# A change to a kernel

A Trainium2 kernel in Tile for eight cores. Each change is traced through the code before it is run; then its result is given, and at the end why.

## The inputs

From the reference program:

~~~python
D_MODEL = 1024
BATCH = 1
SEQ = 1024
DEPTH = 1
DEC_BATCH = 1
DEC_SEQ = 512
PAST_LEN = 128
N_HEADS_M = 4
DH_M = 256
W_M = N_HEADS_M * DH_M
CHUNK = 64
N_HEADS_A = 16
N_KV_A = 4
GROUP_A = N_HEADS_A // N_KV_A
DH_A = 64
W_A = N_HEADS_A * DH_A
Q_BLOCK = 128
GRID_W = 64
AXIS_DIM = DH_A // 2
ROPE_THETA = 10000.0
EPS = 1e-6
SPLIT_SIZES = (W_M, W_M, W_M, W_M, W_M, 4 * N_HEADS_M,
               W_A, N_KV_A * DH_A, N_KV_A * DH_A, W_A, D_MODEL, D_MODEL)
N_IN_COLS = sum(SPLIT_SIZES)
kernel_name = "hybrid_mlstm_gqa_axial_encoder"
_drawn_inputs = setup_float32
def setup_float32(seed: int = 0) -> dict:
    key = jax.random.key(0)
    ks = jax.random.split(key, 14)
    nrm = jax.random.normal
    x_prompt = nrm(ks[0], (BATCH, SEQ, D_MODEL), jnp.float32)
    x_sample = nrm(ks[1], (DEC_BATCH, DEC_SEQ, D_MODEL), jnp.float32)
    w_in = nrm(ks[2], (DEPTH, D_MODEL, N_IN_COLS), jnp.float32) * D_MODEL ** -0.5
    ib = 0.1 * nrm(ks[3], (DEPTH, 2, 1, N_HEADS_M), jnp.float32)
    fb = jnp.linspace(3.0, 6.0, N_HEADS_M, dtype=jnp.float32) + 0.1 * nrm(ks[4], (DEPTH, 2, 1, N_HEADS_M), jnp.float32)
    b_if = jnp.concatenate([ib, fb], axis=2)
    norm_pre = 1.0 + 0.05 * nrm(ks[5], (DEPTH, D_MODEL), jnp.float32)
    q_gain = 1.0 + 0.05 * nrm(ks[6], (DEPTH, DH_A), jnp.float32)
    k_gain = 1.0 + 0.05 * nrm(ks[7], (DEPTH, DH_A), jnp.float32)
    w_mo = nrm(ks[8], (DEPTH, W_M, D_MODEL), jnp.float32) * W_M ** -0.5
    w_ao = nrm(ks[9], (DEPTH, W_A, D_MODEL), jnp.float32) * W_A ** -0.5
    w_out = nrm(ks[10], (DEPTH, D_MODEL, D_MODEL), jnp.float32) * D_MODEL ** -0.5
    norm_final = 1.0 + 0.05 * nrm(ks[11], (D_MODEL,), jnp.float32)
    return {"x_prompt": x_prompt, "x_sample": x_sample, "w_in": w_in, "b_if": b_if,
            "norm_pre": norm_pre, "q_gain": q_gain, "k_gain": k_gain, "w_mo": w_mo,
            "w_ao": w_ao, "w_out": w_out, "norm_final": norm_final}
def setup_float32(seed=0):
    import zlib
    import numpy as np
    out = dict(_drawn_inputs(seed))
    spreads = {}
    factors = {'q_gain': 8.0, 'k_gain': 8.0, 'w_ao': 2.946}
    for name, (base, spread) in spreads.items():
        noise = np.random.default_rng([zlib.crc32(name.encode()), seed]).standard_normal(out[name].shape)
        drawn = base * np.exp(spread * noise) if base else spread * noise
        out[name] = __import__('jax').numpy.asarray(drawn.astype(out[name].dtype))
    for name, factor in factors.items():
        out[name] = (out[name] * factor).astype(out[name].dtype)
    return out
def setup_inputs():
    return {k: jnp.asarray(v).astype(jnp.bfloat16) for k, v in setup_float32(0).items()}
~~~

## The kernel

This version passes the check below. Parts that the changes do not touch are left out, as marked.

~~~python
import functools
import numpy as np
from concourse import mybir, bass
from concourse.libnrt import (
    TRN2_NUM_CORES_PER_NODE as NODE,
    PhysicalAddress,
    get_dma_mask_from_physical,
    logical_to_physical_core_id,
)
from concourse.kernels.custom_comms.operand import DstId, remote_transfer
BF = mybir.dt.bfloat16
F16 = mybir.dt.float16
F32 = mybir.dt.float32
I32 = mybir.dt.int32
A = mybir.ActivationFunctionType
ALU = mybir.AluOpType
AX = mybir.AxisListType
POOL = mybir.EngineType.Pool
EPS = 1e-6
D = 1024
KT = 8
def input_shard_spec():
    head = ("core_b", "hbm")
    return {
        "x_prompt": (None, "core_a", None),
        "x_sample": (None, "core_a", None),
        "b_if": (None, None, None, head),
        "w_mo": (None, None, head),
        "w_ao": (None, None, head),
    }
@functools.cache
def _phys(par):
    return [logical_to_physical_core_id(l, par, trn_type="TRN2") for l in range(NODE)]
def _targets(arm, ranks, per):
    lg = arm.logical
# ... lines 36 to 38 left out
    taken, out = 0, {}
    for d in sorted(ranks, key=lambda d: avail[d].bit_count()):
        e = [i for i in range(15, -1, -1) if (avail[d] & ~taken) >> i & 1][:per]
        assert len(e) == per
# ... lines 43 to 72 left out
PIECES = ((512, 256, 4), (0, 256, 0), (256, 256, 2))
class Kernel:
    def __init__(self, tc, ins, outs):
        self.tc, self.nc, self.ins, self.outs = tc, tc.nc, ins, outs
    def rsqrt16(self, pool, v, n, tag):
        V = self.nc.vector
        y = pool.tile([128, n], F32, name=tag + "_y")
        z = pool.tile([128, n], F32, name=tag + "_z")
        w = pool.tile([128, n], F32, name=tag + "_w")
        t = pool.tile([128, n], F32, name=tag + "_t")
        i = pool.tile([128, n], I32, name=tag + "_i")
        V.tensor_single_scalar(i[:], v.bitcast(I32), 1, op=ALU.arith_shift_right)
        V.tensor_scalar(y[:].bitcast(I32), i[:], -1.0, float(0x5F3759DF), op0=ALU.mult, op1=ALU.add)
        for src, dst, c in ((y, z, 3.0), (z, w, 12.0)):
            if n == 1:
                V.scalar_tensor_tensor(t[:], src[:], src[:], v, op0=ALU.mult, op1=ALU.mult)
            else:
                V.tensor_tensor(t[:], src[:], src[:], op=ALU.mult)
                V.tensor_tensor(t[:], t[:], v, op=ALU.mult)
            V.scalar_tensor_tensor(dst[:], t[:], c, src[:], op0=ALU.subtract, op1=ALU.mult)
        return w
    def rpow(self, pool, ss, tag):
        G = self.nc.gpsimd
        v = pool.tile([128, 1], F32, name=tag + "_v")
        r = pool.tile([128, 1], F32, name=tag + "_r")
        G.tensor_scalar(v[:], ss, EPS, None, op0=ALU.add)
        G.tensor_tensor(r[:], v[:], self.mhalf[:], op=ALU.pow)
        return r
    def run(self):
        tc, nc, ins, outs = self.tc, self.nc, self.ins, self.outs
        V, S, G, T = nc.vector, nc.scalar, nc.gpsimd, nc.tensor
        rope, cst, sel, hfv = _tables()
# ... lines 105 to 107 left out
        hot_d = nc.inline_tensor(np.ascontiguousarray(np.broadcast_to(np.tile(np.eye(4, dtype=np.float32), (1, 4))[:, None], (4, 128, 16))), name="hot_tab")
        hfv_d = nc.inline_tensor(hfv, name="hfv_tab")
        fin = nc.dram_tensor("fin_buf", [1536, D], BF)
        with (
            tc.sbuf_pool(name="const", bufs=1) as P,
            tc.sbuf_pool(name="wts", bufs=3) as WT,
            tc.sbuf_pool(name="work", bufs=2) as W,
            tc.psum_pool(name="pst", bufs=2) as PB,
            tc.psum_pool(name="pmm", bufs=2) as PM,
            tc.psum_pool(name="pacc", bufs=1) as PA,
            tc.tile_pool(name="dram", bufs=1, space=bass.MemoryType.DRAM) as DP,
        ):
            def psum(shape, dt=F32):
                return PM.tile(shape, dt, name="mm", tag="mm")
            def pmx():
                return PB.tile([128, 512], F32, name="pmx", tag="pmx")
            def pst():
                return PB.tile([128, 512], F32, name="pst", tag="pst")
            def acc(shape, dt=F32):
                return PA.tile(shape, dt, name="acc", tag="acc")
            def gt(shape, dt=F32):
                return PA.tile(shape, dt, name="gt", tag="gt")
            def pre(i, shape, dt=F32):
                return PB.tile(shape, dt, name="pre", tag=("pst", "pmx")[i % 2])
            ld = nc.sync.dma_start
            self.mhalf = P.tile([128, 1], F32, name="mhalf")
            G.memset(self.mhalf[:], -0.5)
            warm = P.tile([128, 1], F32, name="warm")
            S.activation(warm[:], self.mhalf[:], A.Exp)
            x_sb = [W.tile([128, D], BF, name="x_sb", tag="k2", bufs=6) for _ in range(6)]
            def ldx(t):
                src = ins["x_prompt"][0, t * 128:(t + 1) * 128, :] if t < 4 else ins["x_sample"][0, (t - 4) * 128:(t - 3) * 128, :]
                ld(out=x_sb[t][:], in_=src)
            id16 = P.tile([128, 128], F16, name="id16")
            g8 = P.tile([8, 128], BF, name="g8")
            ldx(0)
            ld(out=id16[:], in_=id16_d[:, :])
            ld(out=g8[:], in_=ins["norm_pre"][0].rearrange("(k p) -> k p", p=128))
            ldx(1)
            pid = nc.sync.partition_id()
            h = nc.sync.snap(pid % 4)
            hf = nc.sync.snap(pid // 4)
            w_in = ins["w_in"][0].rearrange("(kt p) n -> p kt n", p=128)
            def wtile(name):
                return WT.tile([128, KT, 512], BF, name=name, tag="w")
            wA, wV, wkq, wC, wG = (wtile(n) for n in ("wA", "wV", "wkq", "wC", "wG"))
            wk, wq = wkq[:, :, 0:256], wkq[:, :, 256:512]
            ld(out=wA[:, :, 0:256], in_=w_in[:, :, bass.ds(h * 256 + 5136, 256)])
            ld(out=wA[:, :, 256:320], in_=w_in[:, :, bass.ds(h * 64 + 6160, 64)])
            ldx(2)
            ld(out=wA[:, :, 320:384], in_=w_in[:, :, bass.ds(h * 64 + 6416, 64)])
            ld(out=wA[:, :, 384:400], in_=w_in[:, :, 5120:5136])
            gains = P.tile([128, 2, 64], BF, name="gains")
            ld(out=gains[:, 0], in_=ins["q_gain"][0].partition_broadcast(128))
            ld(out=gains[:, 1], in_=ins["k_gain"][0].partition_broadcast(128))
            ldx(3)
            rp = W.tile([128, 6, 128], F32, name="rp", tag="pr")
            ld(out=rp[:, 0:4], in_=rope_d[bass.ds(hf * 512, 512), :].rearrange("(t p) d -> p t d", p=128))
            ldx(4)
            ld(out=rp[:, 4:6], in_=rope_d[bass.ds(hf * 256, 256), :].rearrange("(t p) d -> p t d", p=128))
            ldx(5)
            hot = P.tile([128, 16], F32, name="hot")
            ld(out=hot[:], in_=hot_d[bass.ds(h, 1)].rearrange("a p d -> p (a d)"))
            hfs = P.tile([128, 2], F32, name="hfs")
            ld(out=hfs[:], in_=hfv_d[bass.ds(hf, 1)].rearrange("a p d -> p (a d)"))
            bif = P.tile([128, 4], BF, name="bif")
            ld(out=bif[:], in_=ins["b_if"][0].rearrange("a b c -> (a b c)").partition_broadcast(128))
            ld(out=wV[:, :, 0:256], in_=w_in[:, :, bass.ds(h * 256 + 2048, 256)])
            ld(out=wV[:, :, 256:512], in_=w_in[:, :, bass.ds(h * 256 + 6672, 256)])
            ident = P.tile([128, 4, 128], F32, name="ident")
            ld(out=ident[:], in_=cst_d[:, :].rearrange("p (a b) -> p a b", a=4))
            idf, trif, trib, onesm = (ident[:, i] for i in range(4))
            ld(out=wk, in_=w_in[:, :, bass.ds(h * 256 + 1024, 256)])
            ld(out=wq, in_=w_in[:, :, bass.ds(h * 256, 256)])
            ld(out=wC[:, :, 0:256], in_=w_in[:, :, bass.ds(h * 256 + 3072, 256)])
            ld(out=wC[:, :, 256:512], in_=w_in[:, :, bass.ds(h * 256 + 4096, 256)])
            ld(out=wG[:, :, 0:256], in_=w_in[:, :, bass.ds(h * 256 + 7696, 256)])
            ld(out=wG[:, :, 256:512], in_=w_in[:, :, bass.ds(h * 256 + 8720, 256)])
            wam = wtile("wam")
            wao, wmo = wam[:, :, 0:256], wam[:, :, 256:512]
            wout = [wtile("wout0"), wtile("wout1")]
            ld(out=wao, in_=ins["w_ao"][0].rearrange("(kt p) n -> p kt n", p=128))
            ld(out=wmo, in_=ins["w_mo"][0].rearrange("(kt p) n -> p kt n", p=128))
            for i in range(2):
                ld(out=wout[i][:], in_=ins["w_out"][0].rearrange("(kt p) n -> p kt n", p=128)[:, :, i * 512:(i + 1) * 512])
            kT_o = P.tile([128, 2, 768], F16, name="kT_o")
            v_o = P.tile([128, 6, 257], F16, name="v_o")
            ka_o = P.tile([65, 768], F16, name="ka_o")
            va_o = P.tile([128, 6, 65], F16, name="va_o")
            gall = P.tile([128, 2, 24], F32, name="gall")
            gaA = [P.tile([128, 4, 2, 256], BF, name="gaA%d" % i) for i in range(3)]
            gaM = [P.tile([128, 4, 2, 256], BF, name="gaM%d" % i) for i in range(3)]
            mgr_s = P.tile([128, 4, 2, 64], BF, name="mgr_s")
            mgr_p = P.tile([128, 4, 2, 128], BF, name="mgr_p")
            G.memset(ka_o[64:65, :], 64.0)
            kT = P.tile([128, 2, 768], F16, name="kT")
            v_w = P.tile([128, 6, 257], F16, name="v_w")
            kaT = P.tile([65, 768], F16, name="kaT")
            va_w = P.tile([128, 6, 65], F16, name="va_w")
# ... lines 207 to 209 left out
            gown = P.tile([128, 24], F32, name="gown")
            with tc.collective(
                replica_groups=[list(range(8))],
                shared_outs=[kT_o[:], v_o[:], ka_o[:], va_o[:], gall[:], mgr_s[:], mgr_p[:], fin[:, :]] + [x[:] for x in gaA + gaM],
                sems=16,
            ) as cc:
                self.body(locals())
                pid_a = nc.partition_id()
            with tc.If(pid_a == 0):
                ld(out=outs[1][0].rearrange("(a b) d -> a (b d)", b=8), in_=fin[1024:1536, :].rearrange("(a b) d -> a (b d)", b=8))
                ld(out=outs[0][0], in_=fin[0:1024, :])
    def body(self, env):
        import types
        g = types.SimpleNamespace(**{k: v for k, v in env.items() if k != "self"})
        tc, nc = self.tc, self.nc
        V, S, G, T = nc.vector, nc.scalar, nc.gpsimd, nc.tensor
        P, W, cc = g.P, g.W, g.cc
        psum, pst, pmx, acc, gt, pre = g.psum, g.pst, g.pmx, g.acc, g.gt, g.pre
        mm = T.matmul
        def send(slot, src, dst, dsts, per):
            for arm in tc.SwitchCoreId([POOL], n=NODE):
                r = arm.logical % 8
                tg = _targets(arm, dsts(r), per)
                cc.remote_dma_fused([
                    remote_transfer(dst_ids=[d], dma_engine_mask=m, remote_sem=cc.sems[slot].sem, src=src(dr), dst=dst(r))
                    for dr, d, m in tg
                ])
        def got(slot, inc, buf, ns):
            cc.wait_inc(cc.sems[slot], inc, acquire=[buf], expected_ns=ns)
        pg = acc([128, 8])
        mm(pg[:], g.g8[:], g.id16[0:8, 0:8], start=True, stop=True)
        gcol = P.tile([128, 8], F32, name="gcol")
        V.tensor_copy(gcol[:], pg[:])
        def tables(c):
            G.tensor_scalar(gsc[:, 0, c], g.gains[:, c], 1.0 / 16, None, op0=ALU.mult)
            for f in range(2):
                G.tensor_copy(gw[:, c, :, f], gv[:, c, :, 1 - f])
            for i in range(2):
                G.tensor_tensor(cosg[:, i, c], g.rp[:, :, i * 64:(i + 1) * 64], gsc[:, i, c].unsqueeze(1).to_broadcast([128, 6, 64]), op=ALU.mult)
        gsc = P.tile([128, 2, 2, 64], F32, name="gsc")
        gv = gsc[:, 0].rearrange("p c (x f d) -> p c x f d", x=2, f=2)
        gw = gsc[:, 1].rearrange("p c (x f d) -> p c x f d", x=2, f=2)
        cosg = W.tile([128, 2, 2, 6, 64], F32, name="cosg", tag="cg", bufs=1)
        xT = W.tile([128, KT, 768], F16, name="xT", tag="xT", bufs=1)
        with tc.manual_schedule(engines={POOL}):
            for t in range(6):
                junk = W.tile([128, D], BF, name="junk", bufs=1)
                ssq = W.tile([128, 1], F32, name="ssq")
                S.activation(junk[:], g.x_sb[t][:], A.Square, scale=1.0 / 32, accum_out=ssq[:])
                r = self.rpow(W, ssq[:], "xr")
                xs = g.x_sb[t][:].bitcast(F16)
                V.tensor_scalar(xs, g.x_sb[t][:], r[:], None, op0=ALU.mult)
                pt = pre(t, [128, KT, 128], F16)
                for k in range(KT):
                    T.transpose(pt[:, k], xs[:, k * 128:(k + 1) * 128], g.id16[:])
                c = slice(t * 128, (t + 1) * 128)
                V.tensor_tensor(xT[:, 0:4, c], pt[:, 0:4], gcol[:, 0:4].unsqueeze(2).to_broadcast([128, 4, 128]), op=ALU.mult)
                for k in range(4, 8):
                    S.mul(xT[:, k, c], pt[:, k], gcol[:, k:k + 1])
                if t == 3:
                    tables(0)
                if t == 5:
                    tables(1)
        def feat(dst_fn, w, ncol):
            for c in range(ncol):
                for (o, n) in ((0, 512), (512, 256)):
                    ps = psum([128, 512])
                    for k in range(KT):
                        mm(ps[:, 0:n], w[:, k, c * 128:(c + 1) * 128], xT[:, k, o:o + n], start=k == 0, stop=k == KT - 1)
                    dst_fn(c, o, n, ps[:, 0:n])
        def tok(t, w, n):
            ps = psum([128, 512])
            for k in range(KT):
                mm(ps[:, 0:n], xT[:, k, t * 128:(t + 1) * 128], w[:, k, 0:n], start=k == 0, stop=k == KT - 1)
            return ps
        qT = P.tile([65, 4, 768], F16, name="qT")
        kvg = W.tile([128, 6, 144], F32, name="kvg", tag="pr")
        def rope(src, n, a, b, c, t):
            def tab(i):
                x = cosg[:, i, c, t]
                return x if len(x.shape) == 3 else x.unsqueeze(1).to_broadcast([128, n, 64])
            V.tensor_tensor(a, src, tab(0), op=ALU.mult)
            sv = src.rearrange("p n (x f d) -> p n x f d", x=2, f=2)
            bv = b.rearrange("p n (x f d) -> p n x f d", x=2, f=2)
            s = cosg[:, 1, c, t]
            for f in range(2):
                if len(s.shape) == 3:
                    st = s.rearrange("p n (x f d) -> p n x f d", x=2, f=2)[:, :, :, f]
                else:
                    st = s.rearrange("p (x f d) -> p x f d", x=2, f=2)[:, :, f].unsqueeze(1).to_broadcast([128, n, 2, 16])
                V.tensor_tensor(bv[:, :, :, f], sv[:, :, :, 1 - f], st, op=ALU.mult)
        def rms16(sq, n, tag):
            ss = W.tile([128, n], F32, name=tag + "_ss")
            V.tensor_reduce(ss[:], sq, axis=AX.X, op=ALU.add)
            V.tensor_scalar(ss[:], ss[:], 1.0 / 64, EPS, op0=ALU.mult, op1=ALU.add)
            return self.rsqrt16(W, ss[:], n, tag)
        for t0 in range(0, 6, 2):
            sq = W.tile([128, 8, 64], F32, name="sq", bufs=1)
            ra = W.tile([128, 8, 64], F32, name="ra")
            rb = W.tile([128, 8, 64], F32, name="rb")
# ... lines 310 to 318 left out
            qo = W.tile([128, 8, 64], F16, name="qo")
# ... lines 320 to 327 left out
        ksq = W.tile([128, 6, 64], F32, name="ksq", tag="sq", bufs=1)
        S.activation(ksq[:], kraw, A.Square)
        ka = W.tile([128, 6, 64], F32, name="ka", tag="ra")
        kb = W.tile([128, 6, 64], F32, name="kb", tag="rb")
# ... lines 332 to 334 left out
        ko = W.tile([128, 6, 64], F16, name="ko", tag="qo")
        V.tensor_tensor(ko[:], ka[:], rk[:].unsqueeze(2).to_broadcast([128, 6, 64]), op=ALU.mult)
        pt = gt([64, 6, 128], F16)
# ... lines 338 to 340 left out
        gsel = W.tile([128, 6, 16], F32, name="gsel", bufs=1)
        V.tensor_tensor(gsel[:], kvg[:, :, 128:144], g.hot[:].unsqueeze(1).to_broadcast([128, 6, 16]), op=ALU.mult)
        gse2 = W.tile([128, 6, 4], F32, name="gse2", bufs=1)
# ... lines 344 to 352 left out
        GG = P.tile([128, 4, 12], F32, name="GG")
# ... lines 354 to 359 left out
        lf = P.tile([128, 2, 12], F32, name="lf")
        ab = W.tile([128, 2, 12], F32, name="ab")
# ... lines 362 to 370 left out
        tot = P.tile([128, 2, 12], F32, name="tot")
        V.tensor_copy(tot[:], ptt)
        inc = P.tile([128, 2, 12], F32, name="inc")
        ones12 = P.tile([128, 12], F32, name="ones12")
# ... lines 375 to 380 left out
        Fc = P.tile([128, 2, 12], F32, name="Fc")
        V.tensor_tensor(Fc[:], inc[:], pc, op=ALU.add)
        u = P.tile([128, 2, 32], F32, name="u")
# ... lines 384 to 387 left out
        uT = P.tile([64, 128], F32, name="uT")
        V.tensor_copy(uT[:], pu[:])
        cmx = P.tile([64, 128], F32, name="cmx")
# ... lines 391 to 393 left out
        tmx = P.tile([64, 1], F32, name="tmx")
# ... lines 395 to 399 left out
        trow = P.tile([1, 64], F32, name="trow")
        V.tensor_copy(trow[:], pr_[:])
        crow = P.tile([1, 64], F32, name="crow")
# ... lines 403 to 409 left out
        ccol = P.tile([64, 1], F32, name="ccol")
        V.tensor_copy(ccol[:], pcr[:])
        Mr = P.tile([64, 128], F32, name="Mr")
# ... lines 413 to 415 left out
        mtk = P.tile([128, 2, 12], F32, name="mtk")
        V.tensor_tensor(mtk[:], pm[:].rearrange("p (a b) -> p a b", a=2)[:, :, 0:12], Fc[:], op=ALU.add)
        Mneg = P.tile([64, 128], F32, name="Mneg")
        V.tensor_scalar(Mneg[:], Mr[:], -1.0, None, op0=ALU.mult)
        Md = g.DP.tile([64, 128], F32, name="Md")
        g.ld(out=Md[:], in_=Mneg[:])
        NB = W.tile([128, 3, 768], F32, name="NB", tag="cg", bufs=1)
# ... lines 423 to 425 left out
        def own(dst, src):
            for (o, n, q) in ((0, 4, 0), (8, 2, 4)):
                df = W.tile([128, 2, 4], F32, name="own_d")
                V.tensor_tensor(df[:, :, 0:n], src[:, :, o + n:o + 2 * n], src[:, :, o:o + n], op=ALU.subtract)
                V.scalar_tensor_tensor(dst[:, :, q:q + n], df[:, :, 0:n], g.hfs[:, 0:1], src[:, :, o:o + n], op0=ALU.mult, op1=ALU.add)
        uo = P.tile([128, 2, 6], F32, name="uo")
        own(uo, u)
        mo = P.tile([128, 2, 6], F32, name="mo")
        own(mo, mtk)
        en = P.tile([128, 2, 6], F32, name="en")
        S.activation(en[:], mo[:], A.Exp, scale=-1.0)
        ux = P.tile([128, 6], F32, name="ux")
        for (o, n, q) in ((0, 4, 0), (8, 2, 4)):
            tx = W.tile([128, 4], F32, name="tx")
# ... lines 440 to 442 left out
        attU = W.tile([128, 6, 256], F16, name="attU", bufs=1)
        idb = P.tile([128, 128], BF, name="idb")
        G.tensor_copy(idb[:], g.id16[:])
        def row_max(o, n, nt, a):
            mx = W.tile([128, nt, 2], F32, name="mx%d" % nt)
# ... lines 448 to 459 left out
            nm = W.tile([128, 4], F16, name="nm")
# ... lines 461 to 467 left out
        def attend(o, n, nt, t0, a):
            pr = W.tile([128, 8, 512], F16, name="pr", tag="pr")
# ... lines 470 to 481 left out
            rd = W.tile([128, 4], F32, name="rd")
# ... lines 483 to 485 left out
        row_max(*todo[0][:3], todo[0][4])
        for i, job in enumerate(todo):
            if i + 1 < len(todo):
                row_max(*todo[i + 1][:3], todo[i + 1][4])
            attend(*job)
        gateA = P.tile([128, 6, 256], F16, name="gateA")
        for t in range(6):
            ps = tok(t, g.wV, 512)
            S.copy(g.v_w[:, t, 0:256], ps[:, 0:256])
            th = W.tile([128, 256], F16, name="th", tag="thC")
            S.activation(th[:], ps[:, 256:512], A.Tanh, scale=0.5)
            tz = W.tile([128, 256], F16, name="tz", tag="tzC")
            S.copy(tz[:], ps[:, 256:512])
            G.tensor_scalar(th[:], th[:], 1.0, None, op0=ALU.add)
            G.tensor_tensor(gateA[:, t], tz[:], th[:], op=ALU.mult)
        feat(lambda c, o, n, ps: S.mul(g.kT[:, c, o:o + n], ps, 1.0 / 16), g.wk, 2)
        send(2, lambda d: g.v_w[:], lambda r: g.v_o[:], peer, 8)
        got(2, 8, g.v_o[:], 5000)
        send(1, lambda d: g.kT[:], lambda r: g.kT_o[:], peer, 8)
        got(1, 8, g.kT_o[:], 6000)
        attA = W.tile([128, 6, 256], BF, name="attA", bufs=1)
        aT = [P.tile([128, 2, 256], BF, name="aT%d" % i) for i in range(3)]
        def to_feat(src, dst, t0):
            pt = pre(1, [128, 2, 2, 128], BF)
            for u in range(2):
                for p in range(2):
                    T.transpose(pt[:, p, u], src[:, t0 + u, p * 128:(p + 1) * 128], idb[:])
            V.tensor_copy(dst[:].rearrange("p c (u d) -> p c u d", u=2), pt[:])
        group = lambda r: [r // 4 * 4 + i for i in range(4)]
        for i, (_, _, tp) in enumerate(PIECES):
            V.tensor_tensor(attA[:, tp:tp + 2], attU[:, tp:tp + 2], gateA[:, tp:tp + 2], op=ALU.mult)
            to_feat(attA, aT[i], tp)
            send(5 + i, lambda d: aT[i][:], lambda r: g.gaA[i][:, r % 4], group, 4)
            got(5 + i, 16, g.gaA[i][:], 5000)
        xr = [W.tile([128, D], BF, name="xr0", tag="ra"), W.tile([128, D], BF, name="xr1", tag="rb")]
        nf_bc = W.tile([128, D], BF, name="nf_bc", tag="ra")
        g.ld(out=xr[0][:], in_=self.ins["x_prompt"][0, bass.ds(g.h * 128, 128), :])
        g.ld(out=xr[1][0:64], in_=self.ins["x_sample"][0, bass.ds(g.h * 64, 64), :])
        g.ld(out=nf_bc[:], in_=self.ins["norm_final"][:].partition_broadcast(128))
        qmT = P.tile([128, 2, 768], F16, name="qmT")
        feat(lambda c, o, n, ps: S.copy(qmT[:, c, o:o + n], ps), g.wq, 2)
        gateM = P.tile([128, 6, 256], F16, name="gateM")
        for t in (4, 5, 0, 1, 2, 3):
            ps = tok(t, g.wC, 512)
            th = W.tile([128, 512], F16, name="thC")
            S.activation(th[:], ps[:], A.Tanh, scale=0.5)
            tz = W.tile([128, 256], F16, name="tzC")
            S.copy(tz[:], ps[:, 256:512])
            V.scalar_tensor_tensor(tz[:], th[:, 256:512], 1.0, tz[:], op0=ALU.add, op1=ALU.mult)
            V.scalar_tensor_tensor(gateM[:, t], th[:, 0:256], 1.0, tz[:], op0=ALU.add, op1=ALU.mult)
        hM = W.tile([128, 6, 256], BF, name="hM", bufs=1)
        mT = [P.tile([128, 2, 256], BF, name="mT%d" % i) for i in range(3)]
        for (o, n, nt, t0) in ((512, 256, 2, 4), (0, 512, 4, 0)):
            sdx = W.tile([128, nt, n], BF, name="sdx%d" % o, bufs=1)
            ntri = nt * (nt + 1) // 2
            sdt = W.tile([128, 2, ntri * 128], BF, name="sdt%d" % o, bufs=1)
            def tri(d, i, j0, j1):
                base = i * nt - i * (i - 1) // 2 - i if d == 0 else i * (i + 1) // 2
                return sdt[:, d, (base + j0) * 128:(base + j1) * 128]
            for i in range(nt):
                ps = pst()
                for c in range(2):
                    mm(ps[:, 0:n], g.kT[:, c, o + i * 128:o + (i + 1) * 128], qmT[:, c, o:o + n], start=c == 0, stop=c == 1)
                lo, hi = i * 128, i * 128 + 128
                df = W.tile([128, 512], BF, name="Df", tag="D", bufs=4)
                S.activation(df[:, lo:n], NB[:, 0, o + lo:o + n], A.Exp, bias=uo[:, 0, t0 + i:t0 + i + 1])
                G.affine_select(df[:, lo:hi], df[:, lo:hi], pattern=[[1, 128]], compare_op=ALU.is_ge, fill=0.0, base=0, channel_multiplier=-1)
                V.tensor_tensor(tri(0, i, i, nt), ps[:, lo:n], df[:, lo:n], op=ALU.mult)
                db = W.tile([128, 512], BF, name="Db", tag="D", bufs=4)
                S.activation(db[:, 0:hi], NB[:, 1, o:o + hi], A.Exp, bias=uo[:, 1, t0 + i:t0 + i + 1])
                G.affine_select(db[:, lo:hi], db[:, lo:hi], pattern=[[-1, 128]], compare_op=ALU.is_ge, fill=0.0, base=0, channel_multiplier=1)
                V.tensor_tensor(tri(1, i, 0, i + 1), ps[:, 0:hi], db[:, 0:hi], op=ALU.mult)
            for i in range(nt):
# ... lines 559 to 561 left out
                dx = W.tile([128, 512], BF, name="Dx", tag="D", bufs=4)
                S.activation(dx[:, 0:n], NB[:, 2, o:o + n], A.Exp, bias=ux[:, t0 + i:t0 + i + 1])
                V.tensor_tensor(sdx[:, i], ps[:, 0:n], dx[:, 0:n], op=ALU.mult)
            for j in range(nt):
# ... lines 566 to 573 left out
                dn = W.tile([128, 2], F32, name="dn")
                dp = W.tile([128, 2], F32, name="dp")
# ... lines 576 to 580 left out
                rc = W.tile([128, 2], F32, name="rc")
                V.reciprocal(rc[:], dn[:])
                rx = W.tile([128, 2], F32, name="rx")
                V.tensor_tensor(rx[:], rc[:], g.hfs[:], op=ALU.mult)
                V.tensor_tensor(rx[:, 0:1], rx[:, 0:1], rx[:, 1:2], op=ALU.add)
                h0 = W.tile([128, 256], F32, name="h0")
                S.mul(h0[:], pd[0][:, 0:256], rc[:, 0:1])
                h1 = W.tile([128, 256], F32, name="h1")
# ... lines 589 to 597 left out
        gm = P.tile([128, 4, 768], F16, name="gm")
        feat(lambda c, o, n, ps: S.activation(gm[:, c, o:o + n], ps, A.Tanh, scale=0.5), g.wG, 4)
        def half_project(w, ga, cg, o, n, y):
            ps = psum([128, 2, 256])
            for c in range(2):
                for k in range(KT):
                    mm(ps[:, c], w[:, k, c * 128:(c + 1) * 128], ga[:, k // 2, k % 2], start=k == 0, stop=k == KT - 1)
            V.scalar_tensor_tensor(y, gm[:, cg:cg + 2, o:o + n], 1.0, ps[:], op0=ALU.add, op1=ALU.mult)
        ya = [P.tile([128, 2, 256], F16, name="ya%d" % i) for i in range(3)]
        def project(i):
            o, n, _ = PIECES[i]
            ym = W.tile([128, 2, 256], F16, name="ym")
            half_project(g.wmo, g.gaM[i], 0, o, n, ym[:])
            q = 64 if i == 0 else 128
            mg = W.tile([128, 256 // q, 2, q], BF, name="mg", bufs=3)
            V.tensor_tensor(mg[:].rearrange("p j c t -> p c j t"), ya[i][:].rearrange("p c (j t) -> p c j t", t=q), ym[:].rearrange("p c (j t) -> p c j t", t=q), op=ALU.add)
            if i == 0:
                send(11, lambda d: mg[:, d % 4], lambda r: g.mgr_s[:, r % 4], group, 4)
                got(11, 16, g.mgr_s[:], 4000)
            else:
                ranks = lambda r: [r // 4 * 4 + 2 * (i - 1) + j for j in range(2)]
                send(12, lambda d: mg[:, d % 2], lambda r: g.mgr_p[:, r % 4], ranks, 4)
        def finish(s):
            n, mgr = (128, g.mgr_p) if s == 0 else (64, g.mgr_s)
            y = W.tile([128, D], F32, name="yf", tag="pr")
            yo = W.tile([128, D], BF, name="yo", tag="k2", bufs=6)
            ss = W.tile([128, 2], F32, name="yss")
            V.memset(ss[:], 1.0)
            for hb in range(2):
                hs = slice(hb * 512, (hb + 1) * 512)
                ps = pst()
                for k in range(KT):
                    mm(ps[0:n], mgr[:, k // 2, k % 2], g.wout[hb][:, k], start=k == 0, stop=k == KT - 1)
                V.scalar_tensor_tensor(y[0:n, hs], ps[0:n], 0.5, xr[s][0:n, hs], op0=ALU.mult, op1=ALU.add)
                junk = W.tile([128, D], BF, name="junk", bufs=1)
                S.activation(junk[0:n, hs], y[0:n, hs], A.Square, scale=1.0 / 32, accum_out=ss[0:n, hb:hb + 1])
            ms = W.tile([128, 1], F32, name="ms")
            V.tensor_tensor(ms[:], ss[:, 0:1], ss[:, 1:2], op=ALU.add)
            r = self.rpow(W, ms[:], "xr")
            V.scalar_tensor_tensor(yo[0:n], y[0:n], r[0:n], nf_bc[0:n], op0=ALU.mult, op1=ALU.mult)
            return yo
        def ship(s, yo):
            n = 128 if s == 0 else 64
            slot = 14 if s == 0 else 13
            for arm in tc.SwitchCoreId([POOL], n=NODE):
                r_ = arm.logical % 8
                (_, d, m), = _targets(arm, [0], 8)
                dst = g.fin[r_ * 128:r_ * 128 + 128, :] if s == 0 else g.fin[1024 + r_ * 64:1024 + r_ * 64 + 64, :]
                cc.remote_dma_fused([remote_transfer(dst_ids=[d], dma_engine_mask=m, remote_sem=cc.sems[slot].sem, src=yo[0:n], dst=dst)])
                if r_ == 0:
                    cc.wait_inc(cc.sems[slot], 64, acquire=[g.fin[0:1024, :] if s == 0 else g.fin[1024:1536, :]])
        def project_a(i):
            half_project(g.wao, g.gaA[i], 2, PIECES[i][0], 256, ya[i][:])
# ... lines 651 to 659 left out
        ship(0, finish(0))
def kernel(tc, ins, outs):
    Kernel(tc, ins, outs).run()
~~~

## The check

Each version is built for the chip and then run in the instruction-level simulator with its race detector on. The run must end, and the outputs must be finite and agree with the reference within bounds. A version can fail by a data race, a semaphore race, a deadlock, NaN or inf, wrong values, a read of memory that it has not written, or a refusal by the build. The simulator fills memory that was never written with NaN and refuses most reads of bytes that still belong to an earlier tile. Tile gives a tile its slot at its first write; tiles of one tag take their slots in the order in which the code first writes them, while other ready work may be reordered; a deadlock over slots is found when the kernel is built.

## Change 1, to the kernel above

~~~diff
--- before.py
+++ after.py
@@ -22,8 +22,8 @@
 def input_shard_spec():
     head = ("core_b", "hbm")
     return {
-        "x_prompt": (None, "core_a", None),
-        "x_sample": (None, "core_a", None),
+        "x_prompt": (None, ("core_a", "core_b", "hbm"), None),
+        "x_sample": (None, ("core_a", "core_b", "hbm"), None),
         "b_if": (None, None, None, head),
         "w_mo": (None, None, head),
         "w_ao": (None, None, head),
@@ -91,12 +91,12 @@
                 V.tensor_tensor(t[:], t[:], v, op=ALU.mult)
             V.scalar_tensor_tensor(dst[:], t[:], c, src[:], op0=ALU.subtract, op1=ALU.mult)
         return w
-    def rpow(self, pool, ss, tag):
+    def rpow(self, pool, ss, tag, n=1):
         G = self.nc.gpsimd
-        v = pool.tile([128, 1], F32, name=tag + "_v")
-        r = pool.tile([128, 1], F32, name=tag + "_r")
+        v = pool.tile([128, n], F32, name=tag + "_v")
+        r = pool.tile([128, n], F32, name=tag + "_r")
         G.tensor_scalar(v[:], ss, EPS, None, op0=ALU.add)
-        G.tensor_tensor(r[:], v[:], self.mhalf[:], op=ALU.pow)
+        G.tensor_tensor(r[:], v[:], self.mhalf[:, 0:n], op=ALU.pow)
         return r
     def run(self):
         tc, nc, ins, outs = self.tc, self.nc, self.ins, self.outs
@@ -110,7 +110,7 @@
         fin = nc.dram_tensor("fin_buf", [1536, D], BF)
         with (
             tc.sbuf_pool(name="const", bufs=1) as P,
-            tc.sbuf_pool(name="wts", bufs=3) as WT,
+            tc.sbuf_pool(name="wts", bufs=4) as WT,
             tc.sbuf_pool(name="work", bufs=2) as W,
             tc.psum_pool(name="pst", bufs=2) as PB,
             tc.psum_pool(name="pmm", bufs=2) as PM,
@@ -130,20 +130,17 @@
             def pre(i, shape, dt=F32):
                 return PB.tile(shape, dt, name="pre", tag=("pst", "pmx")[i % 2])
             ld = nc.sync.dma_start
-            self.mhalf = P.tile([128, 1], F32, name="mhalf")
+            self.mhalf = P.tile([128, 2], F32, name="mhalf")
             G.memset(self.mhalf[:], -0.5)
             warm = P.tile([128, 1], F32, name="warm")
-            S.activation(warm[:], self.mhalf[:], A.Exp)
-            x_sb = [W.tile([128, D], BF, name="x_sb", tag="k2", bufs=6) for _ in range(6)]
-            def ldx(t):
-                src = ins["x_prompt"][0, t * 128:(t + 1) * 128, :] if t < 4 else ins["x_sample"][0, (t - 4) * 128:(t - 3) * 128, :]
-                ld(out=x_sb[t][:], in_=src)
+            S.activation(warm[:], self.mhalf[:, 0:1], A.Exp)
+            x_sb = [W.tile([128, D], BF, name="x_sb", tag="k2", bufs=2) for _ in range(2)]
+            ld(out=x_sb[0][:], in_=ins["x_prompt"][0])
+            ld(out=x_sb[1][0:64], in_=ins["x_sample"][0])
             id16 = P.tile([128, 128], F16, name="id16")
             g8 = P.tile([8, 128], BF, name="g8")
-            ldx(0)
             ld(out=id16[:], in_=id16_d[:, :])
             ld(out=g8[:], in_=ins["norm_pre"][0].rearrange("(k p) -> k p", p=128))
-            ldx(1)
             pid = nc.sync.partition_id()
             h = nc.sync.snap(pid % 4)
             hf = nc.sync.snap(pid // 4)
@@ -154,46 +151,45 @@
             wk, wq = wkq[:, :, 0:256], wkq[:, :, 256:512]
             ld(out=wA[:, :, 0:256], in_=w_in[:, :, bass.ds(h * 256 + 5136, 256)])
             ld(out=wA[:, :, 256:320], in_=w_in[:, :, bass.ds(h * 64 + 6160, 64)])
-            ldx(2)
             ld(out=wA[:, :, 320:384], in_=w_in[:, :, bass.ds(h * 64 + 6416, 64)])
             ld(out=wA[:, :, 384:400], in_=w_in[:, :, 5120:5136])
             gains = P.tile([128, 2, 64], BF, name="gains")
             ld(out=gains[:, 0], in_=ins["q_gain"][0].partition_broadcast(128))
             ld(out=gains[:, 1], in_=ins["k_gain"][0].partition_broadcast(128))
-            ldx(3)
             rp = W.tile([128, 6, 128], F32, name="rp", tag="pr")
             ld(out=rp[:, 0:4], in_=rope_d[bass.ds(hf * 512, 512), :].rearrange("(t p) d -> p t d", p=128))
-            ldx(4)
             ld(out=rp[:, 4:6], in_=rope_d[bass.ds(hf * 256, 256), :].rearrange("(t p) d -> p t d", p=128))
-            ldx(5)
             hot = P.tile([128, 16], F32, name="hot")
             ld(out=hot[:], in_=hot_d[bass.ds(h, 1)].rearrange("a p d -> p (a d)"))
             hfs = P.tile([128, 2], F32, name="hfs")
             ld(out=hfs[:], in_=hfv_d[bass.ds(hf, 1)].rearrange("a p d -> p (a d)"))
             bif = P.tile([128, 4], BF, name="bif")
             ld(out=bif[:], in_=ins["b_if"][0].rearrange("a b c -> (a b c)").partition_broadcast(128))
-            ld(out=wV[:, :, 0:256], in_=w_in[:, :, bass.ds(h * 256 + 2048, 256)])
-            ld(out=wV[:, :, 256:512], in_=w_in[:, :, bass.ds(h * 256 + 6672, 256)])
+            wam = wtile("wam")
+            wao, wmo = wam[:, :, 0:256], wam[:, :, 256:512]
+            wout = [wtile("wout0"), wtile("wout1")]
             ident = P.tile([128, 4, 128], F32, name="ident")
             ld(out=ident[:], in_=cst_d[:, :].rearrange("p (a b) -> p a b", a=4))
             idf, trif, trib, onesm = (ident[:, i] for i in range(4))
-            ld(out=wk, in_=w_in[:, :, bass.ds(h * 256 + 1024, 256)])
-            ld(out=wq, in_=w_in[:, :, bass.ds(h * 256, 256)])
-            ld(out=wC[:, :, 0:256], in_=w_in[:, :, bass.ds(h * 256 + 3072, 256)])
-            ld(out=wC[:, :, 256:512], in_=w_in[:, :, bass.ds(h * 256 + 4096, 256)])
-            ld(out=wG[:, :, 0:256], in_=w_in[:, :, bass.ds(h * 256 + 7696, 256)])
-            ld(out=wG[:, :, 256:512], in_=w_in[:, :, bass.ds(h * 256 + 8720, 256)])
-            wam = wtile("wam")
-            wao, wmo = wam[:, :, 0:256], wam[:, :, 256:512]
-            wout = [wtile("wout0"), wtile("wout1")]
-            ld(out=wao, in_=ins["w_ao"][0].rearrange("(kt p) n -> p kt n", p=128))
-            ld(out=wmo, in_=ins["w_mo"][0].rearrange("(kt p) n -> p kt n", p=128))
-            for i in range(2):
-                ld(out=wout[i][:], in_=ins["w_out"][0].rearrange("(kt p) n -> p kt n", p=128)[:, :, i * 512:(i + 1) * 512])
+            def late_loads():
+                ld(out=wV[:, :, 0:256], in_=w_in[:, :, bass.ds(h * 256 + 2048, 256)])
+                ld(out=wV[:, :, 256:512], in_=w_in[:, :, bass.ds(h * 256 + 6672, 256)])
+                ld(out=wk, in_=w_in[:, :, bass.ds(h * 256 + 1024, 256)])
+                ld(out=wq, in_=w_in[:, :, bass.ds(h * 256, 256)])
+                ld(out=wC[:, :, 0:256], in_=w_in[:, :, bass.ds(h * 256 + 3072, 256)])
+                ld(out=wC[:, :, 256:512], in_=w_in[:, :, bass.ds(h * 256 + 4096, 256)])
+                ld(out=wG[:, :, 0:256], in_=w_in[:, :, bass.ds(h * 256 + 7696, 256)])
+                ld(out=wG[:, :, 256:512], in_=w_in[:, :, bass.ds(h * 256 + 8720, 256)])
+                ld(out=wao, in_=ins["w_ao"][0].rearrange("(kt p) n -> p kt n", p=128))
+                ld(out=wmo, in_=ins["w_mo"][0].rearrange("(kt p) n -> p kt n", p=128))
+                for i in range(2):
+                    ld(out=wout[i][:], in_=ins["w_out"][0].rearrange("(kt p) n -> p kt n", p=128)[:, :, i * 512:(i + 1) * 512])
             kT_o = P.tile([128, 2, 768], F16, name="kT_o")
             v_o = P.tile([128, 6, 257], F16, name="v_o")
             ka_o = P.tile([65, 768], F16, name="ka_o")
             va_o = P.tile([128, 6, 65], F16, name="va_o")
+            xTp = P.tile([128, 4, KT, 128], F16, name="xTp")
+            xTs = P.tile([128, 4, KT, 64], F16, name="xTs")
             gall = P.tile([128, 2, 24], F32, name="gall")
             gaA = [P.tile([128, 4, 2, 256], BF, name="gaA%d" % i) for i in range(3)]
             gaM = [P.tile([128, 4, 2, 256], BF, name="gaM%d" % i) for i in range(3)]
@@ -210,13 +206,13 @@
             gown = P.tile([128, 24], F32, name="gown")
             with tc.collective(
                 replica_groups=[list(range(8))],
-                shared_outs=[kT_o[:], v_o[:], ka_o[:], va_o[:], gall[:], mgr_s[:], mgr_p[:], fin[:, :]] + [x[:] for x in gaA + gaM],
-                sems=16,
+                shared_outs=[xTp[:], xTs[:], kT_o[:], v_o[:], ka_o[:], va_o[:], gall[:], mgr_s[:], mgr_p[:], fin[:, :]] + [x[:] for x in gaA + gaM],
+                sems=17,
             ) as cc:
                 self.body(locals())
                 pid_a = nc.partition_id()
             with tc.If(pid_a == 0):
-                ld(out=outs[1][0].rearrange("(a b) d -> a (b d)", b=8), in_=fin[1024:1536, :].rearrange("(a b) d -> a (b d)", b=8))
+                ld(out=outs[1][0].rearrange("(u a) d -> a u d", u=2), in_=fin[1024:1536, :].rearrange("(u a) d -> a u d", u=2))
                 ld(out=outs[0][0], in_=fin[0:1024, :])
     def body(self, env):
         import types
@@ -250,37 +246,46 @@
         gv = gsc[:, 0].rearrange("p c (x f d) -> p c x f d", x=2, f=2)
         gw = gsc[:, 1].rearrange("p c (x f d) -> p c x f d", x=2, f=2)
         cosg = W.tile([128, 2, 2, 6, 64], F32, name="cosg", tag="cg", bufs=1)
-        xT = W.tile([128, KT, 768], F16, name="xT", tag="xT", bufs=1)
+        group = lambda r: [r // 4 * 4 + i for i in range(4)]
+        xTp, xTs = g.xTp, g.xTs
         with tc.manual_schedule(engines={POOL}):
-            for t in range(6):
-                junk = W.tile([128, D], BF, name="junk", bufs=1)
-                ssq = W.tile([128, 1], F32, name="ssq")
-                S.activation(junk[:], g.x_sb[t][:], A.Square, scale=1.0 / 32, accum_out=ssq[:])
-                r = self.rpow(W, ssq[:], "xr")
-                xs = g.x_sb[t][:].bitcast(F16)
-                V.tensor_scalar(xs, g.x_sb[t][:], r[:], None, op0=ALU.mult)
-                pt = pre(t, [128, KT, 128], F16)
+            ssq = W.tile([128, 2], F32, name="ssq")
+            V.memset(ssq[:], 1.0)
+            junk = W.tile([128, D], BF, name="junk", bufs=1)
+            S.activation(junk[:], g.x_sb[0][:], A.Square, scale=1.0 / 32, accum_out=ssq[:, 0:1])
+            junk2 = W.tile([128, D], BF, name="junk2", tag="ra")
+            V.scalar_tensor_tensor(junk2[0:64], g.x_sb[1][0:64], 1.0 / 1024, g.x_sb[1][0:64], op0=ALU.mult, op1=ALU.mult, accum_out=ssq[0:64, 1:2])
+            r = self.rpow(W, ssq[:], "xr2", 2)
+            for i, (n, dst) in enumerate(((128, xTp), (64, xTs))):
+                xs = g.x_sb[i][:].bitcast(F16)
+                V.tensor_scalar(xs[0:n], g.x_sb[i][0:n], r[0:n, i:i + 1], None, op0=ALU.mult)
+                pt = pre(i, [128, KT, n], F16)
                 for k in range(KT):
-                    T.transpose(pt[:, k], xs[:, k * 128:(k + 1) * 128], g.id16[:])
-                c = slice(t * 128, (t + 1) * 128)
-                V.tensor_tensor(xT[:, 0:4, c], pt[:, 0:4], gcol[:, 0:4].unsqueeze(2).to_broadcast([128, 4, 128]), op=ALU.mult)
+                    T.transpose(pt[:, k], xs[0:n, k * 128:(k + 1) * 128], g.id16[0:n, 0:n])
+                xo = W.tile([128, KT, n], F16, name="xo%d" % i, tag=("rb", "qo")[i])
+                V.tensor_tensor(xo[:, 0:4], pt[:, 0:4], gcol[:, 0:4].unsqueeze(2).to_broadcast([128, 4, n]), op=ALU.mult)
                 for k in range(4, 8):
-                    S.mul(xT[:, k, c], pt[:, k], gcol[:, k:k + 1])
-                if t == 3:
-                    tables(0)
-                if t == 5:
-                    tables(1)
+                    S.mul(xo[:, k], pt[:, k], gcol[:, k:k + 1])
+                send(15 + i, lambda d: xo[:], lambda r: dst[:, r % 4], group, 4)
+            tables(0)
+            tables(1)
+        got(15, 16, xTp[:], 4000)
+        got(16, 16, xTs[:], 4000)
+        S.copy(g.wV[:, 0, 0:1], xo[:, 0, 0:1])
+        g.late_loads()
+        def xk(t, k):
+            return xTp[:, t, k] if t < 4 else xTs[:, 2 * (t - 4):2 * (t - 4) + 2, k]
         def feat(dst_fn, w, ncol):
             for c in range(ncol):
                 for (o, n) in ((0, 512), (512, 256)):
                     ps = psum([128, 512])
                     for k in range(KT):
-                        mm(ps[:, 0:n], w[:, k, c * 128:(c + 1) * 128], xT[:, k, o:o + n], start=k == 0, stop=k == KT - 1)
+                        mm(ps[:, 0:n], w[:, k, c * 128:(c + 1) * 128], (xTs if o else xTp)[:, :, k], start=k == 0, stop=k == KT - 1)
                     dst_fn(c, o, n, ps[:, 0:n])
         def tok(t, w, n):
             ps = psum([128, 512])
             for k in range(KT):
-                mm(ps[:, 0:n], xT[:, k, t * 128:(t + 1) * 128], w[:, k, 0:n], start=k == 0, stop=k == KT - 1)
+                mm(ps[:, 0:n], xk(t, k), w[:, k, 0:n], start=k == 0, stop=k == KT - 1)
             return ps
         qT = P.tile([65, 4, 768], F16, name="qT")
         kvg = W.tile([128, 6, 144], F32, name="kvg", tag="pr")
@@ -511,7 +516,6 @@
                 for p in range(2):
                     T.transpose(pt[:, p, u], src[:, t0 + u, p * 128:(p + 1) * 128], idb[:])
             V.tensor_copy(dst[:].rearrange("p c (u d) -> p c u d", u=2), pt[:])
-        group = lambda r: [r // 4 * 4 + i for i in range(4)]
         for i, (_, _, tp) in enumerate(PIECES):
             V.tensor_tensor(attA[:, tp:tp + 2], attU[:, tp:tp + 2], gateA[:, tp:tp + 2], op=ALU.mult)
             to_feat(attA, aT[i], tp)
@@ -519,8 +523,8 @@
             got(5 + i, 16, g.gaA[i][:], 5000)
         xr = [W.tile([128, D], BF, name="xr0", tag="ra"), W.tile([128, D], BF, name="xr1", tag="rb")]
         nf_bc = W.tile([128, D], BF, name="nf_bc", tag="ra")
-        g.ld(out=xr[0][:], in_=self.ins["x_prompt"][0, bass.ds(g.h * 128, 128), :])
-        g.ld(out=xr[1][0:64], in_=self.ins["x_sample"][0, bass.ds(g.h * 64, 64), :])
+        g.ld(out=xr[0][:], in_=self.ins["x_prompt"][0])
+        g.ld(out=xr[1][0:64], in_=self.ins["x_sample"][0])
         g.ld(out=nf_bc[:], in_=self.ins["norm_final"][:].partition_broadcast(128))
         qmT = P.tile([128, 2, 768], F16, name="qmT")
         feat(lambda c, o, n, ps: S.copy(qmT[:, c, o:o + n], ps), g.wq, 2)
@@ -620,7 +624,7 @@
         def finish(s):
             n, mgr = (128, g.mgr_p) if s == 0 else (64, g.mgr_s)
             y = W.tile([128, D], F32, name="yf", tag="pr")
-            yo = W.tile([128, D], BF, name="yo", tag="k2", bufs=6)
+            yo = W.tile([128, D], BF, name="yo", tag="k2", bufs=2)
             ss = W.tile([128, 2], F32, name="yss")
             V.memset(ss[:], 1.0)
             for hb in range(2):
~~~

### Trace

1. Hunks in order.
 - `input_shard_spec`: `x_prompt` and `x_sample` are now split over all three axes.
 - `rpow`: gains a width `n`; `mhalf` becomes `[128, 2]`.
 - `WT`: `bufs` 3 to 4 on tag "w".
 - Loads: six `x_sb` tiles become two, tag "k2" with 2 slots. The weight loads after `wA` go into `late_loads()`.
 - New `xTp` [128,4,8,128] and `xTs` [128,4,8,64], both in `shared_outs`; `sems` 16 to 17.
 - Output copy of `outs[1]` is rearranged.
 - Body: each core normalises 128 + 64 rows, transposes into `xo` (tags "rb", "qo"), sends on slots 15 and 16, waits, then calls `late_loads`.
 - `feat` and `tok` read `xTp`/`xTs`; `group` moves up; the `xr` loads use the shard; `yo` has 2 slots.

2. Shards. 1024/8 = 128 and 512/8 = 64 rows, which fit `x_sb[0]` and `x_sb[1][0:64]`. The earlier residual load was `x_prompt[0, bass.ds(g.h * 128, 128), :]` inside the `core_a` half, with `h = pid % 4`. With `core_a` leading and the `("core_b", "hbm")` pair following in the order of `head`, the shard of pid is row block `(pid // 4) * 4 + h`. Core 5 has rows 640..767, formerly row 128 of half 1. `ship` writes to `fin[r_ * 128:...]`, the same block. The new `in_=self.ins["x_prompt"][0]` therefore names the same rows.

3. Statistics. `V.memset(ssq[:], 1.0)` covers 128x2. ScalarE then writes column 0 on 128 rows, VectorE writes column 1 on rows 0..63. Rows 64..127 of column 1 stay 1.0, so `rpow` reads no NaN. `(x * 1/1024) * x` summed equals the sum of `(x/32)^2`. Does `accum_out` add the 1.0 already there? `finish` also memsets `ss` to 1.0 before an `accum_out`, on ScalarE. For the VectorE form no printed line shows it. The Trainium skill describes the accumulator output as a second instruction that reads the accumulator out to its destination; that is a store, not an add to memory. The accumulator destination is fp32 and both tensor inputs start at partition 0 in SBUF. `self.mhalf[:, 0:n]` is filled by the memset of both columns; `finish` uses n=1.

4. Scaling and transposes. `xs[0:n]` rewrites `x_sb[i][0:n]` elementwise at equal width. For i=1 only rows 0..63 are loaded and only those are read: `xs[0:n, ...]` with `id16[0:n, 0:n]`. `pt` takes 8*128*2 = 2048 B for i=0, exactly one bank, and 1024 B for i=1. Every two-byte transpose has an even, unit-step run starting on a 4-byte boundary, as the Trainium skill demands of such transposes. `xo[:, 0:4]` comes from VectorE and columns 4..7 from ScalarE, so all 8 k are written before the send.

5. Sends. The lambdas over `xo` and `dst` are called inside `send` during the same trip, so late binding does not matter. Core 5: `group(5)` = 4,5,6,7, written to `xTp[:, 1]` on each. Each receiver gets four senders, and per=4 gives 16, the same count as `got(5 + i, 16, ...)` on `gaA`. Slots 15 and 16 need 17 semaphores. Printed slots are 1, 2, 5..7, 11..14; others are in lines left out. Six low numbers remain for those, and 15 was the only spare index of the old 16, consistent with adding one.

6. Could POOL stall? Order under `manual_schedule`: two `rpow` operations, send 15, send 16, `tables(0)`, `tables(1)`, then the waits. Send 15 needs `xo` of i=0, which needs `r`, already issued. No producer of `xo` depends on `tables`. `tables` needs `rp` and `gains`, loaded early outside `late_loads`. Every core issues both sends before waiting, so no cross-core cycle forms. Whether `SwitchCoreId` is accepted inside `manual_schedule` cannot be read here.

7. Source reuse of `xo`. Tag "rb" has two slots: `xo` 0 in the first, `rb` of t0=0 in the second, `rb` of t0=2 back in the first. Nothing printed in the old code clearly reuses a sent slot: `mg` has three slots for three tiles, `aT` is constant. Is the reuse ordered after the remote reads? The `src` is an operand of `remote_dma_fused`, and Tile generates a release depending on all accessors of a tile. If the accessor's completion covers the source read, the reuse waits. `got(15)` alone would not prove it, since it counts arrivals here, not departures to peers. How the fused transfer signals local completion is not printed; this stays as the main residual risk. Tag "qo" is the same: `xo` 1, then `qo` of t0=0 and t0=2.

8. Weight slots. First writes: `wA`, `wV` (by `S.copy(g.wV[:, 0, 0:1], xo[:, 0, 0:1])`), `wkq`, `wC`, then `wG` after `wA`, `wam` after `wV`, `wout0` after `wkq`, `wout1` after `wC`. `wG` waits for projection reads of `wA`; `wam` for `tok(t, g.wV, 512)`; `wout0` for `feat(..., g.wq, 2)`; `wout1` for the `gateM` loop. None of these users needs the later tile, since `wam` is first used in `project_a`, and `wout` in `finish`. Other sync loads can be scheduled meanwhile. The one-column copy is overwritten by `ld(out=wV[:, :, 0:256])`, a tracked write after write, and reads written bytes. `late_loads` reaches body through `locals()`, and its `w_in`, `h` and tiles exist by then.

9. Other tags. "k2": `x_sb` 0 and 1, then the two `yo`; the first pair dies after its scaling. "ra": `junk2`, three `ra`, `ka`, `xr0`, `nf_bc`; the last two land in different slots and stay live together. "rb" ends with `xr1`. No later allocation in these tags is printed.

10. Matmul operands. `xk(4, k)` = `xTs[:, 0:2, k]`, [128, 2, 64], 128 columns with steps 512 and 1; t=5 takes blocks 2:4. `feat` uses `xTp[:, :, k]` [128,4,128] against `ps[:, 0:512]` and `xTs[:, :, k]` [128,4,64] against 256 columns. Counts match, partition comes from dim 0, and the token order is block then row, as in the old `xT`. A 2-D output beside a 3-D operand is legal for the hardware; whether the builder compares ranks is not shown.

11. Space. Per partition: `xT` leaves 12288 B, `xTp` + `xTs` add 8192 + 4096. "k2" frees 4*2048 = 8192 B, the fourth weight slot adds 8*512*2 = 8192 B. `xo0` and `junk2` are 2048 B and `xo1` 1024 B, equal to their tags' sizes. Net growth is the small `xr2` tiles, about 128 B.

12. Output copy. Both sides use `(u a) d -> a u d` with u=2, so row u*256+a goes to itself. The wait on slot 13 at core 0 is unchanged.

13. Weighing. No certain fault appears: counts, shapes, coverage of written bytes and slot order agree. The riskiest new access is the remote read of `xo` in the reused "rb"/"qo" slots, closed as far as shown by Tile's release after all accessors; a race there would be the first alternative, a builder refusal of the 3-D operands the second. The forecast is a pass.

Verdict before the run: it passes the check (chance of passing: 72 in 100).

### Result

The version was refused by the build.

~~~text
AssertionError: matmul: the stationary operand (lhsT) lowers to [[2048, 128], [512, 2], [1, 64]], which must be a [K, M] pattern with exactly one free dimension (got 3 dims including the partition dim); slice or rearrange lhsT so its free dims merge (the compiler back end: "RHS AP can only have one free dimension")
~~~

## Trying a fix

The message names the stationary operand of a matmul: 128 partitions of row step 2048 elements, then [512, 2] and [1, 64], where one free dimension is allowed. `tok` passes `xk(t, k)` as stationary, and for t of 4 or 5 that is `xTs[:, 2 * (t - 4):2 * (t - 4) + 2, k]`. In `xTs` [128, 4, 8, 64] a sender block takes 8 * 64 = 512 elements, so two blocks of one k are 512 apart while each run has 64; they cannot merge. The line of `xk` that replaced the contiguous slice of `xT` sets this off. `feat` has the split operand as moving, and `xTp[:, t, k]` is one run. A repair must load one run at a time. Two products of 64 rows keep the contiguous remote writes and need no copy buffer.

~~~diff
--- before.py
+++ after.py
@@ -274,6 +274,8 @@
         S.copy(g.wV[:, 0, 0:1], xo[:, 0, 0:1])
         g.late_loads()
-        def xk(t, k):
-            return xTp[:, t, k] if t < 4 else xTs[:, 2 * (t - 4):2 * (t - 4) + 2, k]
+        def xk(t):
+            if t < 4:
+                return [(0, 128, xTp[:, t])]
+            return [(64 * j, 64, xTs[:, 2 * (t - 4) + j]) for j in range(2)]
         def feat(dst_fn, w, ncol):
             for c in range(ncol):
@@ -285,6 +287,7 @@
         def tok(t, w, n):
             ps = psum([128, 512])
-            for k in range(KT):
-                mm(ps[:, 0:n], xk(t, k), w[:, k, 0:n], start=k == 0, stop=k == KT - 1)
+            for p, m, x in xk(t):
+                for k in range(KT):
+                    mm(ps[p:p + m, 0:n], x[:, k], w[:, k, 0:n], start=k == 0, stop=k == KT - 1)
             return ps
         qT = P.tile([65, 4, 768], F16, name="qT")
~~~

Each stationary operand now has one run of 128 or 64 elements. The two halves write PSUM partitions 0..63 and 64..127, which are different quadrants, so the second `start` clears no bit of the first group, and all 128 rows are written. No memory is added. Remaining risks are an output that starts at partition 64, the 3-D moving operands in `feat`, the SBUF total with four weight slots, and the remote reads of `xo`, none of which the build has reached for certain. Chance of passing: 66 in 100.

The patched version passed the check.

The run confirms the cause: with one run per stationary operand the build goes through and the check passes; the patched version was not run on a chip. The patch cures the fault and leaves the gather as the change made it. It gives up one 128-column product per `k` for two of 64 in tiles 4 and 5. "A repair must load one run at a time" does not force two products: a layout of `xTs` in which the two blocks of one `k` adjoin would also give one run, of 128 elements.

## Why change 1 failed

The deciding rule comes from the message, which quotes the compiler back end: lhsT must have exactly one free dimension after merging. The rule is on the stationary operand, the second argument of `mm`; the patched version still passes the 3-D slices of `xTp` and `xTs` in `feat` as moving operands. Before the change `tok` took its tokens from `xT[:, k, t * 128:(t + 1) * 128]`, a single run, so the rule was met.

On a chip. The build refuses this version, so no program exists and nothing reaches a chip.

The trace in hindsight. Step 10 went wrong. It formed the right operand, "[128, 2, 64], 128 columns with steps 512 and 1", then closed with "A 2-D output beside a 3-D operand is legal for the hardware; whether the builder compares ranks is not shown." It treated the stationary operand of `tok` and the moving operand of `feat` alike and never asked whether each role allows two free dimensions. The argument order in `tok` shows which role `xk(t, k)` has.

Step 13 carried the error on: its statement that no certain fault appears was false, and with it the forecast of a pass. It ranked a builder refusal of 3-D operands second among the alternatives but blamed no operand in particular. Its favoured risk, reuse of `xo`, is not what the message reports, and the patched version passes with the `xo` lines unchanged.

Step 9 has a smaller slip that decided nothing: the first "k2" pair does not die after its scaling. `xs` is a bitcast of `x_sb[i]`, scaled in place, so the tile lives until the transposes have read it.

To carry over. When a change alters a matmul's stationary operand, whether by the layout of its tensor or by the slice taken of it, write the slice as [step, count] pairs and check that the free dimensions merge into one; a pattern accepted as moving operand may still be refused as lhsT.
